# A change to a kernel

A Trainium2 kernel in Tile. Each change is traced through the code before it is run; then its result is given, and at the end why.

## The inputs

From the reference program:

~~~python
D_MODEL = 1024
BATCH = 1
SEQ = 512
DEPTH = 1
HEAD_DIM = 64
NSA_HEADS = 6
NSA_KV_HEADS = 2
NSA_GROUP = NSA_HEADS // NSA_KV_HEADS
RWKV_HEADS = 4
MOBA_HEADS = 6
D_NSA = NSA_HEADS * HEAD_DIM
D_NSA_KV = NSA_KV_HEADS * HEAD_DIM
D_RWKV = RWKV_HEADS * HEAD_DIM
D_MOBA = MOBA_HEADS * HEAD_DIM
D_MIX = D_NSA + D_RWKV + D_MOBA
CMP_LEN = 32
CMP_STRIDE = 16
CMP_HIDDEN = 256
SLC_BLOCK = 64
SLC_TOPK = 16
WINDOW = 512
N_BRANCH = 3
RW_DECAY_LORA = 32
RW_AAA_LORA = 32
RW_GATE_LORA = 64
RW_DECAY_SCALE = 0.606531
RW_LN_EPS = 64e-5
MOBA_BLOCK = 256
MOBA_TOPK = 3
D_FF = 2816
CONV_WIDTH = 3
Q_CHUNK = 128
NORM_EPS = 1e-6
BIG = 1e9
N_IN_NSA = D_NSA + 6 * D_NSA_KV + NSA_HEADS * N_BRANCH
N_IN_RWKV = 3 * D_RWKV + RW_DECAY_LORA + RW_AAA_LORA + RW_GATE_LORA
N_IN_MOBA = 3 * D_MOBA
N_IN = N_IN_NSA + N_IN_RWKV + N_IN_MOBA
kernel_name = 'hymba_nsa_rwkv7_moba_convglu'
_first_inputs = setup_inputs
_narrow_inputs = setup_inputs
~~~

The reference program's inputs, by name, type and shape:

~~~text
x: float32 [1, 512, 1024]
attn_norm: float32 [1, 1024]
w_in: float32 [1, 1024, 3218]
nsa_cmp_pos: float32 [1, 2, 32, 64]
nsa_cmp_w1: float32 [1, 2, 2048, 256]
nsa_cmp_w2: float32 [1, 2, 256, 64]
nsa_out_gain: float32 [1, 384]
rw_mu: float32 [1, 896]
rw_w0: float32 [1, 256]
rw_w2: float32 [1, 32, 256]
rw_a0: float32 [1, 256]
rw_a2: float32 [1, 32, 256]
rw_g2: float32 [1, 64, 256]
rw_k_k: float32 [1, 256]
rw_k_a: float32 [1, 256]
rw_r_k: float32 [1, 4, 64]
rw_lnx_w: float32 [1, 256]
rw_lnx_b: float32 [1, 256]
moba_out_gain: float32 [1, 384]
w_out: float32 [1, 1024, 1024]
ffn_norm: float32 [1, 1024]
ffn_w_in: float32 [1, 1024, 5632]
ffn_conv_w: float32 [1, 3, 2816]
ffn_conv_b: float32 [1, 2816]
ffn_w_out: float32 [1, 2816, 1024]
final_norm: float32 [1024]
~~~

## The kernel

This version passes the check below. Parts that the changes do not touch are left out, as marked.

~~~python
from contextlib import ExitStack
import numpy as np
import concourse.bass as bass
import concourse.tile as tile
from concourse import mybir
from concourse._compat import with_exitstack
import concourse._compat as _compat
def _quiet(msg, *args, **kwargs):
    pass
_compat.warn_once_per_call_stack = _quiet
_compat.log.warn_once_per_call_stack = _quiet
try:
    bass.log.warn_once_per_call_stack = _quiet
# ... lines 14 to 19 stand in the diff
OP = mybir.AluOpType
AX = mybir.AxisListType
S, D, KT, NT = 512, 1024, 8, 4
FF, NJ = 2816, 22
CH, NCH = 64, 8
# ... lines 25 to 36 left out
NCOLS = _n
CST = {}
_n = 0
for _name, _w in (("ident", 128), ("cmask", 512), ("armask", 128), ("offmask", 64), ("i64", 64),
                  ("bones", 128), ("cadd", 128), ("cmul", 128)):
# ... lines 42 to 54 stand in the diff
    sb = ctx.enter_context(tc.tile_pool(name="sb", bufs=1))
    ps = ctx.enter_context(tc.tile_pool(name="ps", bufs=1, space=bass.MemoryType.PSUM))
    dr = ctx.enter_context(tc.tile_pool(name="dr", bufs=2, space=bass.MemoryType.DRAM))
    def mark(label):
        MARKS.append((label, nc.cur_bb.bb.instructions[-1].name))
    def dump(name, ap):
        if dbg and name in dbg:
            sp.dma_start(dbg[name], ap)
    PB = {"mm": 2, "s": 2, "pt": 1, "ot": 1, "rw": 2}
    def bank(tag, name=None):
# ... lines 65 to 84 stand in the diff
    cstt = sb.tile([128, NCST], F32, name="cstt")
    lorat = sb.tile([128, 256], F32, name="lorat")
# ... lines 87 to 89 left out
    ident = con("ident")
    ones = sb.tile([128, 1], F32, name="ones")
    pool.memset(ones, 1.0)
    mhalf = sb.tile([128, 8], F32, name="mhalf")
    pool.memset(mhalf, -0.5)
    scanm = sb.tile([128, 512], F32, name="scanm")
    pool.memset(scanm, 1.0)
    pool.memset(scanm[:, 0:512:64], 0.0)
    omka = sb.tile([128, 2], F32, name="omka")
    rcol = sb.tile([128, 4], F32, name="rcol")
    wcnt = [0]
    def wunit(raw, w, dve_lo=True):
        hi = sb.tile([128, 512], F32R, name="whi", tag="whi", bufs=4)
        lo = sb.tile([128, 512], F32R, name="wlo", tag="wlo", bufs=4)
# ... lines 104 to 107 left out
    def wload(src, w=1024):
        raw = sb.tile([128, 1024], F32, name="wraw", tag="wraw", bufs=2)
        sp.dma_start(raw[:, :w], src)
        return raw
    def wtiles(src, n=8):
        raw = wload(src, n * 128)
        got = []
        for u in range(0, n, 4):
            m = min(4, n - u)
            hi, lo = wunit(raw[:, u * 128:(u + m) * 128], m * 128)
            for i in range(m):
                got.append((hi[:, i * 128:(i + 1) * 128], lo[:, i * 128:(i + 1) * 128]))
        return got
    def mm3(o, a, b, first, last):
        (ah, al), (bh, bl) = a, b
        pe.matmul(o, ah, bh, start=first, stop=False)
        pe.matmul(o, ah, bl, start=False, stop=False)
# ... lines 125 to 142 stand in the diff
        for t in range(NT):
            pe.matmul(p[:, t:t + 1], acc_t[:, t * 128:(t + 1) * 128], ones, start=True, stop=True)
        ms = sm("ms", 4)
        dve.tensor_scalar(ms, p[:, 0:4], 1.0 / D, EPS, op0=OP.mult, op1=OP.add)
        pool.tensor_tensor(rc, ms, mhalf[:, 0:4], op=OP.pow)
        pb = bank(tag, "rb")
        for t in range(NT):
            pe.matmul(pb[:, t * 128:(t + 1) * 128], rc[:, t:t + 1].to_broadcast([128, 128]), ident,
                      start=True, stop=True)
        rb = sb.tile([128, 512], F32, name="rstdb", tag="rstdb", bufs=1)
        act.copy(rb, pb)
        return rb
    def proj_fm(i):
        p = bank("mm")
        w = wtiles(wA[i])
        for k in range(KT):
            mm3(p, w[k], (xh[k], xl[k]), k == 0, k == KT - 1)
        return p
    rstd_box = [None]
    def consts_late():
# ... lines 163 to 179 stand in the diff
        ch = lambda t: t.rearrange("p (c t) -> p c t", c=NCH)
        rbank = lambda: bank("rw" if p == 0 else "s", "rw")
        mark(f'rwpre{p}')
# ... lines 183 to 205 stand in the diff
            pe.matmul(pss[:, 2 * t:2 * t + 2], sq[:, t * 128:(t + 1) * 128], con("bones")[:, 0:128:64],
                      start=True, stop=True)
# ... lines 208 to 211 left out
        prn = rbank()
        for t in range(NT):
# ... lines 214 to 241 stand in the diff
        mark(f'rwG{p}')
        G = t8("G", (128, 4, 2, 2, 2, CH))
        for c0 in (0, 2):
            pbs = rbank(), rbank()
            for cc in (c0, c0 + 1):
                for j, src in ((0, bb), (1, kb)):
                    o = ((cc - c0) * 2 + j) * 128
                    for par, cp in ((0, 0), (1, 1), (0, 1), (1, 0)):
                        (r0, r1), (q0, q1) = R64[par], R64[cp]
# ... lines 251 to 262 stand in the diff
        s1 = dr.tile([128, 4, 2, CH], F32, name="s1")
        sp.dma_start(s1, G[:, :, :, 0, 0, :])
        NB = sb.tile([64, 16, 16], F32, name="NB", tag="NB", bufs=1)
        for i in range(8):
# ... lines 267 to 272 stand in the diff
        for kk in range(15, 0, -1):
            w = 16 - kk
            tmp = sb.tile([64, 16, 16], F32, name="stmp", tag="stmp", bufs=1)
# ... lines 276 to 284 stand in the diff
            s2 = dr.tile([64, 16, 16], F32, name="s2")
            sp.dma_start(s2, src)
            for i in range(8):
                par, b = divmod(i, 4)
                r0 = par * 64 + 16 * b
                sp.dma_start(ch(dst)[r0:r0 + 16, :, 16 * b:16 * b + 16],
                             s2[i * 8:(i + 1) * 8].rearrange("c i j -> i c j"))
        def tok(src):
            pb = rbank()
            for cc in range(4):
                pe.transpose(pb[:, cc * 128:(cc + 1) * 128], src[:, cc * 128:(cc + 1) * 128], ident)
            return pb
        def tt_(lhs, rhs, n=64):
            outs = []
            per = 512 // (2 * n)
            for c0 in range(0, 4, per):
# ... lines 301 to 306 left out
                outs.append(pb)
            return outs
        mark(f'rwtok{p}')
        TM = t8("TM", (128, 4, 512))
        TA = TM[:, 0:2, :].rearrange("p a n -> p (a n)").rearrange("p (c h a t) -> p c h a t", c=4, h=2, a=2)
# ... lines 312 to 338 stand in the diff
            for cc in range(4):
                for cp, par in ((0, 0), (1, 1), (0, 1), (1, 0)):
# ... lines 341 to 345 left out
        for cp, pb in enumerate(tf_([(lambda cc, h: MU[:, cc, h, 0, :], lambda cc, h: bt[:, cc, h, :])])):
            dve.tensor_tensor(CP(ZT, cp), pb, con("i64")[:, None, :].to_broadcast([128, 4, CH]), op=OP.add)
        for cp, pb in enumerate(tf_([(lambda cc, h: bt[:, cc, h, :], lambda cc, h: MU[:, cc, h, 1, :]),
                                     (lambda cc, h: kt[:, cc, h, :], lambda cc, h: vt[:, cc, h, :])])):
            dve.tensor_tensor(CP(W0, cp), pb, b3(eC[:, cp:8:2], CH), op=OP.mult)
# ... lines 351 to 359 stand in the diff
            sn = ch(Sall)[:, c, :]
# ... lines 361 to 366 stand in the diff
                o = (cc * 2 + par) * 64
# ... lines 368 to 375 stand in the diff
                c = 2 * cc + cp
                if c:
                    (r0, r1), (q0, q1) = R64[par], R64[cp]
                    pe.matmul(pbs[par][q0:q1, cc * 64:(cc + 1) * 64], ch(rT)[r0:r1, c, :], St[c][r0:r1], start=True, stop=True)
        for par in range(2):
            pb = pbs[par][:, 0:256].rearrange("p (c x) -> p c x", c=4)
# ... lines 382 to 409 stand in the diff
        res = []
        for lo, hi in ((0, 64), (64, 128)):
            t = q2("qt", dt=F32R)
            act.copy(t[lo:hi], P[lo:hi])
            dve.tensor_tensor(t[64 - lo:128 - lo], P[lo:hi], t[lo:hi].bitcast(F32), op=OP.subtract)
            res.append(t)
        return res
    def evac_k(p):
        P = q2("P")
        dve.tensor_tensor(P, p, rstd_box[0], op=OP.mult)
        kl = q2("kl", dt=F32R)
        res = []
        for lo, hi in ((0, 64), (64, 128)):
            t = q2("kk", dt=F32R)
            act.copy(t[lo:hi], P[lo:hi])
            act.copy(t[64 - lo:128 - lo], P[lo:hi])
            dve.tensor_tensor(kl[lo:hi], P[lo:hi], t[lo:hi].bitcast(F32), op=OP.subtract)
            res.append((t, kl, lo))
        return res
    def proj_v(w_ap, width, nh, gates=None):
        wt = []
        for u in range(4):
            raw = wload(w_ap[:, 2 * u * width:2 * (u + 1) * width], 2 * width)
            for i in range(2):
                hi = q2("vwh", (128, width), F32R)
                lo = q2("vwl", (128, width), F32R)
                r_ = raw[:, i * width:(i + 1) * width]
                act.copy(hi, r_)
                dve.tensor_tensor(lo, r_, hi.bitcast(F32), op=OP.subtract)
                wt.append((hi, lo))
        vv = [q2("vv", (128, NT, 2, 64), F32R) for _ in range(nh)]
        for t in range(NT):
            p = bank("mm")
            for k in range(KT):
                a = (xh[k][:, t * 128:(t + 1) * 128], xl[k][:, t * 128:(t + 1) * 128])
                mm3(p[:, 0:width], a, wt[k], k == 0, k == KT - 1)
            if gates is not None:
                act.activation(gates[:, t, :], p[:, nh * 64:nh * 64 + 18], AF.Sigmoid, scale=rcol[:, t:t + 1])
            for h in range(nh):
                src = p[:, h * 64:(h + 1) * 64]
                act.activation(vv[h][:, t, 0, :], src, AF.Identity, scale=rcol[:, t:t + 1])
# ... lines 451 to 456 stand in the diff
        pth = t8("pth", (128, 13, 128), F32R)
        ptl = t8("ptl", (128, 13, 128), F32R)
        for i in range(NT):
            n = (i + 1) * 128
            s_ = bank("s")
            qs = slice(i * 128, (i + 1) * 128)
            pe.matmul(s_[:, 0:n], qt[:, qs], kh[:, 0:n], start=True, stop=False)
            pe.matmul(s_[:, 0:n], qt[lo:hi, qs], kl[lo:hi, 0:n], start=False, stop=True)
            P = sb.tile([128, 512], F32, name="prob", tag="prob", bufs=3)
            m = sm("m", 1)
            dve.tensor_tensor_reduce(out=P[:, 0:n], in0=s_[:, 0:n], in1=con("cmask")[:, 512 - n:512], scale=1.0,
                                     scalar=3e38, op0=OP.add, op1=OP.min, accum_out=m)
            act.activation(P[:, 0:n], P[:, 0:n], AF.Exp, bias=m, scale=-1.0, accum_out=sums[:, i, par:par + 1])
            t_ = bank("pt")
            for b in range(i + 1):
                pe.transpose(t_[:, b * 128:(b + 1) * 128], P[:, b * 128:(b + 1) * 128], ident)
            src = t_[:, 0:n].rearrange("p (b q) -> p b q", q=128)
            act.copy(pth[:, i:i + 3 * i + 1:3, :], src)
            dve.tensor_tensor(ptl[:, i:i + 3 * i + 1:3, :], src, pth[:, i:i + 3 * i + 1:3, :].bitcast(F32), op=OP.subtract)
        o = bank("ot")
        for b in range(NT):
            w = vv[:, b].rearrange("p a d -> p (a d)")
# ... lines 479 to 485 stand in the diff
        o = bank(tag)
        for t in range(NT):
# ... lines 488 to 494 stand in the diff
        if r is not None:
            dve.tensor_tensor(ss, ss, r, op=OP.mult)
            dve.tensor_tensor(ss, ss, r, op=OP.mult)
        dve.tensor_scalar(ss, ss, 1.0 / 64, EPS, op0=OP.mult, op1=OP.add)
# ... lines 499 to 509 stand in the diff
    def compress(i_tile, kv):
        p = proj_fm(i_tile)
# ... lines 512 to 518 stand in the diff
            for g in range(2):
                lo, hi = g * 64, g * 64 + 64
                v = P[lo:hi, 16 * half:16 * half + 496].rearrange("p (n a) -> p a n", a=16)
                for par in range(2):
# ... lines 523 to 531 stand in the diff
            for v in range(2):
# ... lines 533 to 540 stand in the diff
        dve.tensor_tensor(hg, hd, hd, op=OP.mult)
# ... lines 542 to 545 left out
        pt_ = bank("ot")
        for t in range(2):
            pe.transpose(pt_[:, t * 64:(t + 1) * 64], hd[:, t * 128:(t + 1) * 128], ident[0:64, 0:64])
        hT = q2("hT", (128, 2, 64))
        act.mul(hT.rearrange("p a n -> p (a n)"), pt_[:, 0:128], 0.5)
        return hT
    def w2c(kv, t):
        o = COLS["w2"][0] + kv * 128 + t * 64
        return colt[:, o:o + 64]
    KC = sb.tile([128, 2, 2, 32], F32R, name="KC")
    Vbd = [sb.tile([64, 128], F32, name=f"Vbd{j}") for j in range(3)]
    def compress_k():
        hT = compress(T_KC, 0)
        p = bank("ot")
        for t in range(2):
            pe.matmul(p[0:64, 0:64], w2c(0, t), hT[:, t, :], start=t == 0, stop=t == 1)
        src = p[0:64, 0:64].rearrange("p (g n) -> p g n", g=2)
        act.copy(KC[0:64, :, 0, :], src)
        act.copy(KC[64:128, :, 0, :], src)
        for lo in (0, 64):
            dve.tensor_tensor(KC[lo:lo + 64, :, 1, :], src, KC[0:64, :, 0, :].bitcast(F32), op=OP.subtract)
    def compress_v():
        hT = compress(T_VC, 1)
        p = bank("ot")
        for a in range(2):
            for g in range(2):
                for t in range(2):
                    pe.matmul(p[a * 32:a * 32 + 32, g * 64:g * 64 + 64], hT[:, t, g * 32:g * 32 + 32], w2c(1, t),
                              start=t == 0, stop=t == 1)
        for j in range(3):
            pool.memset(Vbd[j], 0.0)
            for a in range(2):
                g = (2 * j + a) // 3
                act.copy(Vbd[j][a * 32:a * 32 + 32, a * 64:a * 64 + 64], p[a * 32:a * 32 + 32, g * 64:g * 64 + 64])
    def cmp_attention(qs, gates):
        PT = [q2("pct", (64, NT, 128)) for _ in range(3)]
        for i in range(NT):
            s_ = bank("s")
            for h in range(6):
# ... lines 585 to 591 stand in the diff
            m, z = sm("cm", 6), sm("cz", 6)
            dve.tensor_reduce(m, t, axis=AX.X, op=OP.min)
            dve.tensor_tensor(t, t, b3(m, 32), op=OP.subtract)
# ... lines 595 to 599 left out
            dve.tensor_tensor(z, z, gates[:, i, 0:18:3], op=OP.mult)
            dve.tensor_tensor(t, t, b3(z, 32), op=OP.mult)
            tp = bank("pt")
            for j in range(3):
                pe.transpose(tp[0:64, j * 128:(j + 1) * 128], t[:, 2 * j:2 * j + 2, :].rearrange("p h n -> p (h n)"), ident)
            for j in range(3):
# ... lines 606 to 641 stand in the diff
                head(qn[h], kk[h // 3], vn[(b - 1) * 2 + h // 3], OPt, par, sums)
            c = sm("coef", 8).rearrange("p (t h) -> p t h", h=2)
            dve.reciprocal(c, sums)
# ... lines 645 to 651 stand in the diff
        pool.tensor_tensor(ob[0], ob[0], ob[1], op=OP.add)
        oc = bank("ot")
        for i in range(NT):
            pe.matmul(oc[:, i * 128:(i + 1) * 128], PcT[j][:, i, :], Vbd[j], start=True, stop=True)
# ... lines 656 to 668 stand in the diff
        for k in range(k0, k1):
# ... lines 670 to 676 stand in the diff
            mark(f'moba{h}')
            head(mq[h], mk[h], mv[h], OPt, par, sums)
        r = sm("coef", 8)
        dve.reciprocal(r, sums.rearrange("p t h -> p (t h)"))
        oT[5 + j] = finish_pair(pair_tokens(OPt), col("moba_gain", j), r)
        dump(f"omoba{j}", oT[5 + j][0].bitcast(F32))
    x2 = []
    for dm in range(KT):
        mark(f'woutA{dm}')
        p = wout(dm, 0, 5)
        t, xr2 = q2("x2"), q2("xr2")
        sp.dma_start(xr2, xT[dm * 128:(dm + 1) * 128, :])
        dve.tensor_tensor(t, p, xr2, op=OP.add)
        x2.append(t)
    h2 = []
    acc2 = q2("acc2")
    for dm in range(KT):
# ... lines 694 to 700 left out
        if dm == 0:
            act.activation(acc2, x2[dm], AF.Square)
        else:
            sq = q2("sq2")
            act.activation(sq, x2[dm], AF.Square)
            dve.tensor_tensor(acc2, acc2, sq, op=OP.add)
        dump(f"x2_{dm}", x2[dm])
    acts = []
    rb2 = [None]
    def gate_up(j):
        mark(f'gu{j}')
        pu, pg = bank("s"), bank("mm")
        for s_, p in ((1, pg), (0, pu)):
            w = wtiles(wF[j, s_])
            for k in range(KT):
# ... lines 716 to 725 stand in the diff
        act.activation(c, c, AF.Silu)
        pool.tensor_tensor(c, c, rb2[0], op=OP.mult)
        dve.tensor_tensor(c, c, pu, op=OP.mult)
        if j < 8:
            if j % 2 == 0:
                acts8.append(t8("act8", (128, 4, 512), F32R))
# ... lines 732 to 738 stand in the diff
    acts8 = []
    ab = [bank("pt"), bank("ot"), bank("rw"), bank("rw")]
    def down(j, half, banks, w, tts=range(NT)):
        for t in tts:
            a = tuple(z[:, t * 128:(t + 1) * 128] for z in acts[j])
            mm3(banks[t], a, w, j == 0, j == NJ - 1)
    def w_down(j, half):
        raw = wload(wG[j][:, half * 512:(half + 1) * 512], 512)
        return wunit(raw[:, 0:512], 512)
    x2t = {}
    def x2_tokens():
        for half in range(2):
            for t in range(NT):
# ... lines 752 to 758 stand in the diff
    x2_tokens()
    for j in range(NJ):
        if j + 1 < NJ:
            gate_up(j + 1)
# ... lines 763 to 775 stand in the diff
    NR = 8
    ab2 = [bank("mm"), bank("mm"), bank("s"), bank("s")]
    for j in range(NJ - NR):
        mark(f'down2_{j}')
        down(j, 1, ab2, w_down(j, 1))
    mark('tail')
    wr = []
    for j in range(NJ - NR, NJ):
        raw = wload(wG[j][:, 512:1024], 512)
        hi, lo = xt("w2h"), xt("w2l")
        act.copy(hi, raw[:, 0:512])
        dve.tensor_tensor(lo, raw[:, 0:512], hi.bitcast(F32), op=OP.subtract)
        wr.append((hi, lo))
# ... lines 789 to 797 left out
        for half in range(2):
# ... lines 799 to 801 left out
def _constants():
    c = np.zeros((128, NCST), np.float32)
    p = np.arange(128)
    def put(name, a):
        o, w = CST[name]
        c[:, o:o + w] = a.reshape(128, w)
    put("ident", np.eye(128, dtype=np.float32))
    m = np.zeros((128, 512), np.float32)
    m[:, 384:] = np.where(np.arange(128)[None, :] > p[:, None], np.float32(BIGF), 0)
    put("cmask", m)
    s, t = (p % 64)[:, None], np.arange(64)[None, :]
    put("armask", np.stack([s < t, s <= t], 1).astype(np.float32))
    put("offmask", (s // 16 < t // 16).astype(np.float32))
    put("i64", (s == t).astype(np.float32))
    put("bones", (p[:, None] // 64 == p[None, :] // 64).astype(np.float32))
    n = np.arange(32)
    tok = np.arange(4)[None, :, None] * 128 + p[:, None, None]
    ok = (n * 16 + 31 <= tok) & (n < NCMP)
    put("cadd", np.where(ok, np.float32(0), np.float32(BIGF)))
    put("cmul", ok.astype(np.float32))
    return c
def _kt(w):
    k, n = w.shape
    return w.reshape(k // 128, 128, n).transpose(1, 0, 2)
def _layout(x, attn_norm, w_in, nsa_cmp_pos, nsa_cmp_w1, nsa_cmp_w2, nsa_out_gain, rw_mu, rw_w0, rw_w2, rw_a0,
            rw_a2, rw_g2, rw_k_k, rw_k_a, rw_r_k, rw_lnx_w, rw_lnx_b, moba_out_gain, w_out, ffn_norm, ffn_w_in,
            ffn_conv_w, ffn_conv_b, ffn_w_out, final_norm):
    cols = np.zeros((128, NCOLS), np.float32)
    def put(name, a):
        o, w = COLS[name]
        cols[:, o:o + w] = np.asarray(a).reshape(128, w)
    per = lambda v: np.asarray(v).reshape(-1, 128).T
# ... lines 834 to 838 left out
    ps = nsa_cmp_pos[0].reshape(2, 16, 2, 64).transpose(3, 0, 2, 1).reshape(64, 64)
    put("pos", np.concatenate([ps, ps], 0))
    put("w2", nsa_cmp_w2[0].reshape(2, 2, 128, 64).transpose(2, 0, 1, 3))
    w = w_in[0]
    ar = np.arange
    order = [ar(1170 + 128 * i, 1298 + 128 * i) for i in range(7)]
# ... lines 845 to 860 stand in the diff
    import concourse.bacc as _bacc
# ... lines 862 to 865 left out
    for name, a in host.items():
        arrays[f"in_{name}_dram"] = a
        args[name] = nc.dram_tensor(f"in_{name}_dram", a.shape, mybir.dt.from_np(a.dtype), kind="ExternalInput").ap()
    args["out"] = nc.dram_tensor("out_0_dram", (1, S, D), F32, kind="ExternalOutput").ap()
    with tile.TileContext(nc) as tc:
        hybrid_layer(tc, **args)
    r = _run(nc, [arrays], core_ids=[0])
    return r.results[0]["out_0_dram"]
~~~

## The check

Each version is built for the chip and then run in the instruction-level simulator with its race detector on. The run must end, and the outputs must be finite and agree with the reference within bounds. A version can fail by a data race, a semaphore race, a deadlock, NaN or inf, wrong values, a read of memory that it has not written, or a refusal by the build. The simulator fills memory that was never written with NaN and refuses most reads of bytes that still belong to an earlier tile. Tile gives a tile its slot at its first write; tiles of one tag take their slots in the order in which the code first writes them, while other ready work may be reordered; a deadlock over slots is found when the kernel is built.

## Change 1, to the kernel above

~~~diff
--- before.py
+++ after.py
@@ -14,6 +14,7 @@
 except Exception:
     pass
 MARKS = []
+N0, N1, LAG = 3, 3, 2
 F32 = mybir.dt.float32
 F32R = mybir.dt.float32r
 AF = mybir.ActivationFunctionType
@@ -42,13 +43,12 @@
     CST[_name] = (_n, _w)
     _n += _w
 NCST = _n
-T_R, T_K, T_V, T_LORA, T_KC, T_VC, T_Q, T_KS, T_KW, T_MQ, T_MK = 0, 2, 4, 6, 7, 8, 9, 12, 13, 14, 17
-N_FM = 20
-Q_BUFS = 44
+T_R, T_K, T_V, T_LORA, T_KC, T_VC, T_Q, T_KS, T_KW, T_MQ, T_MK, T_MV = 0, 2, 4, 6, 7, 8, 9, 12, 13, 14, 17, 20
+Q_BUFS, R_BUFS = 23, 22
 def b3(ap, n):
     return ap[:, :, None].to_broadcast([ap.shape[0], ap.shape[1], n])
 @with_exitstack
-def hybrid_layer(ctx: ExitStack, tc: tile.TileContext, xT, cst, cols, lora, fgain, wA, wVn, wVm, cw1,
+def hybrid_layer(ctx: ExitStack, tc: tile.TileContext, xT, cst, cols, lora, fgain, wA, wVn, cw1,
                  wO, wF, wG, out, dbg=None):
     nc = tc.nc
     act, dve, pool, pe, sp = nc.scalar, nc.vector, nc.gpsimd, nc.tensor, nc.sync
@@ -65,20 +65,29 @@
         return ps.tile([128, 512], F32, name=name or tag, tag="b_" + tag, bufs=PB[tag])
     def q2(name, shape=(128, 512), dt=F32):
         return sb.tile(list(shape), dt, name=name, tag="q", bufs=Q_BUFS)
+    def r2(name, shape=(128, 512), dt=F32):
+        return sb.tile(list(shape), dt, name=name, tag="rk", bufs=R_BUFS)
     def xt(name, dt=F32R):
         return sb.tile([128, 512], dt, name=name, tag="x", bufs=16)
+    xtn = xt
     def t8(name, shape, dt=F32):
         return sb.tile(list(shape), dt, name=name, tag="t8", bufs=4)
     def sm(name, n, tag="sm", bufs=12):
         return sb.tile([128, n], F32, name=name, tag=tag, bufs=bufs)
-    xr = []
-    for k in range(KT):
-        t = q2(f"xr{k}")
-        sp.dma_start(t, xT[k * 128:(k + 1) * 128, :])
-        xr.append(t)
-        if k == 0:
-            colt = sb.tile([128, NCOLS], F32, name="colt")
-            sp.dma_start(colt, cols)
+    xr = [r2(f"xr{k}") for k in range(KT)]
+    colt = sb.tile([128, NCOLS], F32, name="colt")
+    first = [T_LORA, T_R, T_K, T_V]
+    fraw = [t8("fraw", (128, 1024)) for _ in first]
+    def load_x(k):
+        sp.dma_start(xr[k], xT[k * 128:(k + 1) * 128, :])
+    load_x(0)
+    sp.dma_start(colt, cols)
+    sp.dma_start(fraw[0], wA[first[0]])
+    for i in range(1, 4):
+        load_x(2 * i - 1)
+        sp.dma_start(fraw[i], wA[first[i]])
+        load_x(2 * i)
+    load_x(7)
     def col(name, i=0):
         o = COLS[name][0] + i
         return colt[:, o:o + 1]
@@ -125,18 +134,32 @@
         pe.matmul(o, al, bh, start=False, stop=last)
     mark('norm')
     xh, xl = [], []
-    acc = q2("acc")
+    acc = r2("acc")
+    fw = [[] for _ in first]
+    def first_unit(i, u):
+        raw = fraw[i][:, u * 512:(u + 1) * 512]
+        hi, lo = q2("fwh", dt=F32R), q2("fwl", dt=F32R)
+        act.copy(hi, raw)
+        (pool if u else dve).tensor_tensor(lo, raw, hi.bitcast(F32), op=OP.subtract)
+        fw[i] += [(hi[:, j * 128:(j + 1) * 128], lo[:, j * 128:(j + 1) * 128]) for j in range(4)]
     for k in range(KT):
         h, l = xt("xh"), xt("xl")
         act.activation(h, xr[k], AF.Identity, scale=col("attn_norm", k))
         dve.scalar_tensor_tensor(l, xr[k], col("attn_norm", k), h.bitcast(F32), op0=OP.mult, op1=OP.subtract)
         xh.append(h)
         xl.append(l)
+        if k % 2 == 0:
+            first_unit(k // 2, 0)
+        else:
+            first_unit(k // 2, 1)
         if k == 0:
             act.activation(acc, xr[k], AF.Square)
         else:
-            sq = q2("sq")
-            act.activation(sq, xr[k], AF.Square)
+            sq = r2("sq")
+            if k % 2:
+                pool.tensor_tensor(sq, xr[k], xr[k], op=OP.mult)
+            else:
+                act.activation(sq, xr[k], AF.Square)
             dve.tensor_tensor(acc, acc, sq, op=OP.add)
     def rstd_tokens(acc_t, rc, tag):
         p = bank(tag, "rs")
@@ -163,17 +186,16 @@
         sp.dma_start(cstt, cst)
         sp.dma_start(lorat, lora)
         dve.tensor_scalar(omka, colt[:, COLS["k_a"][0]:COLS["k_a"][0] + 2], -1.0, 1.0, op0=OP.mult, op1=OP.add)
-    def rw_in(i):
+    def rw_in(i, p=None):
         mark(f'rwproj{i}')
-        p = proj_fm(i)
-        if rstd_box[0] is None:
-            rstd_box[0] = rstd_tokens(acc, rcol, "rw")
-        ex = q2("ex", (128, 513))
+        if p is None:
+            p = proj_fm(i)
+        ex = r2("ex", (128, 513))
         pool.memset(ex[:, 0:1], 0.0)
         dve.tensor_tensor(ex[:, 1:513], p, rstd_box[0], op=OP.mult)
-        d = q2("d")
+        d = r2("d")
         pool.tensor_tensor(d, ex[:, 0:512], ex[:, 1:513], op=OP.subtract)
-        o = q2("rwin")
+        o = r2("rwin")
         dve.scalar_tensor_tensor(o, d, col("mu", i), ex[:, 1:513], op0=OP.mult, op1=OP.add)
         return o
     def rw_pair(p, r, k, v, L):
@@ -183,23 +205,25 @@
         cs0 = p * 128
         pw, pa = rbank(), rbank()
         pe.matmul(pw, lorat[0:32, cs0:cs0 + 128], L[0:32], start=True, stop=True)
-        sg = q2("sg")
+        sg = r2("sg")
         act.activation(sg, pw, AF.Sigmoid, bias=col("w0", p))
         pe.matmul(pa, lorat[32:64, cs0:cs0 + 128], L[32:64], start=True, stop=True)
-        a = q2("a")
+        a = r2("a")
         act.activation(a, pa, AF.Sigmoid, bias=col("a0", p))
         pg = rbank()
         pe.matmul(pg, lorat[64:128, cs0:cs0 + 128], L[64:128], start=True, stop=True)
-        g = q2("g")
+        g = r2("g")
         act.copy(g, pg)
-        cs = q2("cs")
+        yield
+        cs = r2("cs")
         dve.tensor_tensor_scan(cs, scanm, sg, 0.0, op0=OP.mult, op1=OP.add)
-        E = q2("E", (128, NCH, CH + 1))
+        E = r2("E", (128, NCH, CH + 1))
         pool.memset(E[:, :, 0:1], 1.0)
         act.activation(E[:, :, 1:CH + 1], ch(cs), AF.Exp, scale=-DECAY)
-        Ei = q2("Ei")
+        Ei = r2("Ei")
         act.activation(Ei, cs, AF.Exp, scale=DECAY)
-        sq = q2("ksq")
+        yield
+        sq = r2("ksq")
         act.activation(sq, k, AF.Square, scale=col("k_k", p))
         pss = rbank()
         for t in range(NT):
@@ -214,28 +238,32 @@
             rb = sb.tile([128, 2, 64], F32, name="rnb", tag="rnb", bufs=2)
             dve.tensor_copy(rb, b3(rn2[:, 2 * t:2 * t + 2], 64))
             pe.matmul(prn[:, t * 128:(t + 1) * 128], rb.rearrange("p a b -> p (a b)"), ident, start=True, stop=True)
-        kkn = q2("kkn")
+        yield
+        kkn = r2("kkn")
         dve.scalar_tensor_tensor(kkn, k, col("k_k", p), prn, op0=OP.mult, op1=OP.mult)
-        t1 = q2("t1")
+        t1 = r2("t1")
         dve.tensor_scalar(t1, a, col("k_a", p), omka[:, p:p + 1], op0=OP.mult, op1=OP.add)
-        k2 = q2("k2")
+        k2 = r2("k2")
         pool.tensor_tensor(k2, k, t1, op=OP.mult)
+        yield
         big = t8("abk", (128, 4, 512))
         AR = big[:, 0:2, :]
         bb, kb = big[:, 2, :], big[:, 3, :]
         dve.scalar_tensor_tensor(ch(AR[:, 0, :]), ch(kkn), -1.0, E[:, :, 0:CH], op0=OP.mult, op1=OP.mult)
         dve.tensor_tensor(ch(AR[:, 1, :]), ch(r), E[:, :, 1:CH + 1], op=OP.mult)
-        t2 = q2("t2")
+        yield
+        t2 = r2("t2")
         pool.tensor_tensor(t2, kkn, a, op=OP.mult)
         dve.tensor_tensor(bb, t2, Ei, op=OP.mult)
         dve.tensor_tensor(kb, k2, Ei, op=OP.mult)
         eC = sm("eC", 8)
         dve.tensor_copy(eC, E[:, :, CH])
-        rb_ = q2("rb_")
+        yield
+        rb_ = r2("rb_")
         dve.scalar_tensor_tensor(rb_, r, col("r_k", p), k2, op0=OP.mult, op1=OP.mult)
         pbn = rbank()
         pe.matmul(pbn, con("bones"), rb_, start=True, stop=True)
-        bv = q2("bv")
+        bv = r2("bv")
         dve.tensor_tensor(bv, pbn, v, op=OP.mult)
         R64 = ((0, 64), (64, 128))
         TS = lambda t: t.rearrange("p (c h x) -> p c h x", c=4, h=2)
@@ -251,12 +279,14 @@
                         c = 2 * cc + cp
                         pe.matmul(pbs[par][q0:q1, o:o + 128], src[r0:r1, c * 64:(c + 1) * 64],
                                   AR[r0:r1, :, c * 64:(c + 1) * 64], start=True, stop=True)
+            yield
             for par in range(2):
                 for k_ in range(2):
                     dve.tensor_tensor(G[:, c0 + k_, par].rearrange("p j a t -> p j (a t)"),
                                       pbs[par][:, k_ * 256:(k_ + 1) * 256].rearrange("p (j n) -> p j n", j=2),
                                       con("armask")[:, None, :].to_broadcast([128, 2, 128]), op=OP.mult)
-        R = q2("R")
+        yield
+        R = r2("R")
         for cc in range(4):
             pool.tensor_tensor(TS(R)[:, cc], G[:, cc, :, 0, 0, :], con("offmask")[:, None, :].to_broadcast([128, 2, CH]), op=OP.mult)
         mark(f'rwsub{p}')
@@ -267,6 +297,7 @@
             par, b = divmod(i, 4)
             r0 = par * 64 + 16 * b
             sp.dma_start(NB[i * 8:(i + 1) * 8], s1[r0:r0 + 16, :, :, 16 * b:16 * b + 16].rearrange("i c h j -> (c h) i j"))
+        yield
         X = sb.tile([64, 16, 16], F32, name="X", tag="X", bufs=1)
         pool.memset(X, 0.0)
         pool.memset(X.rearrange("p i j -> p (i j)")[:, 0:256:17], 1.0)
@@ -276,9 +307,11 @@
             dve.tensor_tensor(tmp[:, 0:kk, 0:w], NB[:, 0:kk, kk:kk + 1].to_broadcast([64, kk, w]),
                               X[:, kk:kk + 1, kk:16].to_broadcast([64, kk, w]), op=OP.mult)
             dve.tensor_tensor(X[:, 0:kk, kk:16], X[:, 0:kk, kk:16], tmp[:, 0:kk, 0:w], op=OP.add)
+        yield
         XX = sb.tile([64, 16, 16], F32, name="XX", tag="XX", bufs=1)
         dve.tensor_copy(XX, X.rearrange("p i j -> p j i"))
-        Dv, DvT = q2("Dv"), q2("DvT")
+        yield
+        Dv, DvT = r2("Dv"), r2("DvT")
         pool.memset(Dv, 0.0)
         pool.memset(DvT, 0.0)
         for src, dst in ((XX, DvT), (X, Dv)):
@@ -312,27 +345,34 @@
         MU = TM[:, 2:4, :].rearrange("p a n -> p (a n)").rearrange("p (c h a t) -> p c h a t", c=4, h=2, a=2)
         TAv, MUv = (z.rearrange("p c h a t -> p (c h) a t") for z in (TA, MU))
         act.copy(TAv[:, :, 0, :], ch(tok(AR[:, 0, :])))
-        bt, kt, vt = q2("bt"), q2("kt"), q2("vt")
+        yield
+        bt, kt, vt = r2("bt"), r2("kt"), r2("vt")
         act.copy(bt, tok(bb))
+        yield
         act.copy(kt, tok(kb))
         act.copy(vt, tok(v))
         bt, kt, vt = TS(bt), TS(kt), TS(vt)
+        yield
         pb, = tt_(lambda cc, h: G[:, cc, h, 1, 0, :], lambda cc, h: vt[:, cc, h, :])
         act.copy(TAv[:, :, 1, :], ch(pb))
         mark(f'rwinv{p}')
-        QT = q2("QT")
+        yield
+        QT = r2("QT")
         pb, = tt_(lambda cc, h: TS(R)[:, cc, h, :], lambda cc, h: TS(DvT)[:, cc, h, :])
         act.copy(QT, pb)
         Y = Dv
         for it in range(3):
-            Yn = q2("Y")
+            yield
+            Yn = r2("Y")
             pb, = tt_(lambda cc, h: TS(QT)[:, cc, h, :], lambda cc, h: TS(Y)[:, cc, h, :])
             dve.tensor_tensor(Yn, pb, Dv, op=OP.add)
             Y = Yn
+        yield
         for i, pb in enumerate(tt_(lambda cc, h: TS(Y)[:, cc, h, :], lambda cc, h: TA[:, cc, h], n=128)):
             act.copy(MU[:, 2 * i:2 * i + 2].rearrange("p c h a t -> p (c h a t)"), pb)
         mark(f'rwZ{p}')
-        ZT, W0, rT = q2("ZT"), q2("W0"), q2("rT")
+        yield
+        ZT, W0, rT = r2("ZT"), r2("W0"), r2("rT")
         CP = lambda t, cp: t.rearrange("p (c q x) -> p c q x", c=4, q=2)[:, :, cp, :]
         def tf_(terms):
             pbs = rbank(), rbank()
@@ -351,9 +391,11 @@
         for cp, pb in enumerate(tf_([(lambda cc, h: MU[:, cc, h, 0, :], lambda cc, h: G[:, cc, h, 0, 1, :])])):
             dve.tensor_tensor(CP(rT, cp), pb, CP(AR[:, 1, :], cp), op=OP.add)
         mark(f'rwchain{p}')
+        yield
         St = [None, ch(W0)[:, 0, :]]
-        Sall = q2("Sall")
+        Sall = r2("Sall")
         for c in range(1, NCH - 1):
+            yield
             pb = rbank()
             for r0, r1 in R64:
                 pe.matmul(pb[r0:r1, 0:64], ch(ZT)[r0:r1, c, :], St[c][r0:r1], start=True, stop=True)
@@ -361,6 +403,7 @@
             dve.scalar_tensor_tensor(sn, pb[:, 0:64], eC[:, c:c + 1], ch(W0)[:, c, :], op0=OP.mult, op1=OP.add)
             St.append(sn)
         mark(f'rwO{p}')
+        yield
         po = rbank()
         for cc in range(4):
             for par in range(2):
@@ -368,8 +411,9 @@
                 for j, rhs in ((0, MU[:, cc, par, 1, :]), (1, vt[:, cc, par, :])):
                     for q0, q1 in R64:
                         pe.matmul(po[q0:q1, o:o + 64], G[q0:q1, cc, par, j, 1, :], rhs[q0:q1], start=j == 0, stop=j == 1)
-        O = q2("O")
+        O = r2("O")
         act.copy(O, po)
+        yield
         pbs = rbank(), rbank()
         for cc in range(4):
             for par, cp in ((0, 0), (1, 1), (0, 1), (1, 0)):
@@ -382,28 +426,33 @@
             Ov = TS(O)[:, :, par, :]
             dve.tensor_tensor(Ov[64:128, 0:1], Ov[64:128, 0:1], pb[64:128, 0:1], op=OP.add)
             dve.tensor_tensor(Ov[:, 1:4], Ov[:, 1:4], pb[:, 1:4], op=OP.add)
+        yield
         mean, var, rs = sm("mean", 8), sm("var", 8), sm("rs", 8)
         dve.tensor_reduce(mean, ch(O), axis=AX.X, op=OP.add)
         dve.tensor_scalar(mean, mean, 1.0 / 64, None, op0=OP.mult)
-        cen = q2("cen")
+        yield
+        cen = r2("cen")
         dve.tensor_tensor(ch(cen), ch(O), b3(mean, CH), op=OP.subtract)
-        csq = q2("csq")
+        csq = r2("csq")
         act.activation(csq, cen, AF.Square)
+        yield
         dve.tensor_reduce(var, ch(csq), axis=AX.X, op=OP.add)
         dve.tensor_scalar(var, var, 1.0 / 64, LN_EPS, op0=OP.mult, op1=OP.add)
         pool.tensor_tensor(rs, var, mhalf, op=OP.pow)
-        on = q2("on")
+        yield
+        on = r2("on")
         dve.tensor_tensor(ch(on), ch(cen), b3(rs, CH), op=OP.mult)
         pt_ = tok(on)
-        y = q2("y")
+        yield
+        y = r2("y")
         act.activation(y, pt_, AF.Identity, scale=col("lnx_w", p), bias=col("lnx_b", p))
         pool.tensor_tensor(y, y, bv, op=OP.add)
-        o = q2("o")
+        o = r2("o")
         dve.tensor_tensor(o, y, g, op=OP.mult)
-        oh, ol = q2("oh", dt=F32R), q2("ol", dt=F32R)
+        oh, ol = r2("oh", dt=F32R), r2("ol", dt=F32R)
         act.copy(oh, o)
         dve.tensor_tensor(ol, o, oh.bitcast(F32), op=OP.subtract)
-        return oh, ol
+        oT[3 + p] = oh, ol
     def evac_q(p):
         P = q2("P")
         dve.scalar_tensor_tensor(P, p, -0.125, rstd_box[0], op0=OP.mult, op1=OP.mult)
@@ -451,6 +500,21 @@
                 dve.scalar_tensor_tensor(vv[h][:, t, 1, :], src, rcol[:, t:t + 1], vv[h][:, t, 0, :].bitcast(F32),
                                          op0=OP.mult, op1=OP.subtract)
         return vv
+    def proj_vt(i):
+        p = proj_fm(i)
+        P = q2("P")
+        dve.tensor_tensor(P, p, rstd_box[0], op=OP.mult)
+        pt_ = bank("mm")
+        for t in range(NT):
+            pe.transpose(pt_[:, t * 128:(t + 1) * 128], P[:, t * 128:(t + 1) * 128], ident)
+        src = pt_.rearrange("p (t h d) -> p t h d", t=NT, h=2)
+        vv = []
+        for h in range(2):
+            v = q2("vv", (128, NT, 2, 64), F32R)
+            act.copy(v[:, :, 0, :], src[:, :, h, :])
+            dve.tensor_tensor(v[:, :, 1, :], src[:, :, h, :], v[:, :, 0, :].bitcast(F32), op=OP.subtract)
+            vv.append(v)
+        return vv
     def head(qt, kk, vv, OP_, par, sums):
         kh, kl, lo = kk
         hi = lo + 64
@@ -479,7 +543,7 @@
             for j, t in ((0, pth), (1, ptl)):
                 pe.matmul(o[:, b * 128:512], w, t[:, 4 * b:3 * b + 4, :], start=b == 0 and j == 0,
                           stop=b == NT - 1 and j == 1)
-        tmp = q2("otmp")
+        tmp = r2("otmp")
         act.copy(tmp[0:64], o[64:128])
         dve.tensor_tensor(OP_[par * 64:par * 64 + 64, :], o[0:64], tmp[0:64], op=OP.add)
     def pair_tokens(OPt, tag="ot"):
@@ -488,7 +552,7 @@
             pe.transpose(o[:, t * 128:(t + 1) * 128], OPt[:, t * 128:(t + 1) * 128], ident)
         return o
     def finish_pair(src, gain_col, r=None):
-        sq = q2("sqo")
+        sq = r2("sqo")
         act.activation(sq, src, AF.Square)
         ss, c0 = sm("ss", 8), sm("c0", 8)
         dve.tensor_reduce(ss, sq.rearrange("p (h d) -> p h d", d=64), axis=AX.X, op=OP.add)
@@ -499,11 +563,11 @@
         pool.tensor_tensor(c0, ss, mhalf, op=OP.pow)
         if r is not None:
             dve.tensor_tensor(c0, c0, r, op=OP.mult)
-        on = q2("ono")
+        on = r2("ono")
         dve.tensor_tensor(on.rearrange("p (h d) -> p h d", d=64), src.rearrange("p (h d) -> p h d", d=64),
                           b3(c0, 64), op=OP.mult)
         pt_ = pair_tokens(on, "ot")
-        oh, ol = q2("oh", dt=F32R), q2("ol", dt=F32R)
+        oh, ol = (r2 if r is None else xtn)("oh", dt=F32R), (r2 if r is None else xtn)("ol", dt=F32R)
         act.activation(oh, pt_, AF.Identity, scale=gain_col)
         dve.scalar_tensor_tensor(ol, pt_, gain_col, oh.bitcast(F32), op0=OP.mult, op1=OP.subtract)
         return oh, ol
@@ -512,7 +576,7 @@
         P = q2("cP")
         dve.tensor_tensor(P, p, rstd_box[0], op=OP.mult)
         o0 = COLS["pos"][0] + kv * 32
-        bhl = t8("bhl", (128, 16, 128), F32R)
+        bhl = []
         for half in range(2):
             blk = q2("blk", (128, 8, 2, 32))
             pool.memset(blk[:, :, :, NCMP:32], 0.0)
@@ -523,9 +587,11 @@
                     pos = colt[lo:hi, o0 + par * 16 + half * 8:o0 + par * 16 + half * 8 + 8]
                     dve.tensor_tensor(blk[par * 64:par * 64 + 64, :, g, 0:NCMP], v[:, par:16:2, :], b3(pos, NCMP), op=OP.add)
             f = blk.rearrange("p a g n -> p a (g n)")
-            h = bhl[:, half * 8:half * 8 + 8]
-            act.copy(h[:, :, 0:64], f)
-            dve.tensor_tensor(h[:, :, 64:128], f, h[:, :, 0:64].bitcast(F32), op=OP.subtract)
+            for u in range(2):
+                h = q2("bhl", (128, 4, 128), F32R)
+                act.copy(h[:, :, 0:64], f[:, 4 * u:4 * u + 4])
+                dve.tensor_tensor(h[:, :, 64:128], f[:, 4 * u:4 * u + 4], h[:, :, 0:64].bitcast(F32), op=OP.subtract)
+                bhl.append(h)
         ph = bank("pt")
         for u in range(4):
             raw = wload(cw1[kv, :, u * 1024:(u + 1) * 1024])
@@ -533,8 +599,8 @@
                 hi, lo = wunit(raw[:, v * 512:(v + 1) * 512], 512)
                 for i in range(2):
                     tp = u * 4 + v * 2 + i
-                    pe.matmul(ph[:, 0:256], bhl[:, tp, :], hi[:, i * 256:(i + 1) * 256], start=tp == 0, stop=False)
-                    pe.matmul(ph[:, 0:256], bhl[:, tp, :], lo[:, i * 256:(i + 1) * 256], start=False, stop=tp == 15)
+                    pe.matmul(ph[:, 0:256], bhl[tp // 4][:, tp % 4, :], hi[:, i * 256:(i + 1) * 256], start=tp == 0, stop=False)
+                    pe.matmul(ph[:, 0:256], bhl[tp // 4][:, tp % 4, :], lo[:, i * 256:(i + 1) * 256], start=False, stop=tp == 15)
         hl, hd, hg = q2("hl", (64, 256)), q2("hd", (64, 256)), q2("hg", (64, 256))
         act.copy(hl, ph[64:128, 0:256])
         dve.tensor_tensor(hd, ph[0:64, 0:256], hl, op=OP.add)
@@ -585,7 +651,7 @@
                 pe.matmul(s_[:, h * 64:h * 64 + 64], qs[h][:, i * 128:(i + 1) * 128],
                           KC[:, h // 3].rearrange("p a n -> p (a n)"), start=True, stop=True)
             sv = s_[:, 0:384].rearrange("p (h a n) -> p h a n", h=6, a=2)
-            t = q2("ct", (128, 6, 32))
+            t = r2("ct", (128, 6, 32))
             ca, cm = con("cadd")[:, i * 32:(i + 1) * 32], con("cmul")[:, i * 32:(i + 1) * 32]
             dve.tensor_tensor(t, sv[:, :, 0, :], ca[:, None, :].to_broadcast([128, 6, 32]), op=OP.add)
             dve.tensor_tensor(t, t, sv[:, :, 1, :], op=OP.add)
@@ -606,36 +672,70 @@
                 act.copy(PT[j][:, i, :], tp[0:64, j * 128:(j + 1) * 128])
         return PT
     consts_late()
-    L = rw_in(T_LORA)
+    oT = [None] * 8
+    fb = [bank("mm"), bank("mm"), bank("pt"), bank("ot")]
+    mark('first')
+    for k in range(KT):
+        for i in range(4):
+            mm3(fb[i], fw[i][k], (xh[k], xl[k]), k == 0, k == KT - 1)
+    rstd_box[0] = rstd_tokens(acc, rcol, "rw")
+    L = rw_in(T_LORA, fb[0])
     act.activation(L[0:32], L[0:32], AF.Tanh)
     act.activation(L[64:128], L[64:128], AF.Sigmoid)
-    o_rw = []
-    rin = [[rw_in(T_R + p), rw_in(T_K + p), rw_in(T_V + p)] for p in range(2)]
-    oT = [None] * 8
-    for p in range(2):
-        oT[3 + p] = rw_pair(p, *rin[p], L)
-        dump(f"orw{p}", oT[3 + p][0].bitcast(F32))
+    rin0 = [rw_in(T_R, fb[1]), rw_in(T_K, fb[2]), rw_in(T_V, fb[3])]
+    rin1 = []
+    def run(g, n):
+        for _ in range(n):
+            try:
+                next(g)
+            except StopIteration:
+                return True
+        return False
     gates = sb.tile([128, NT, 18], F32, name="gates")
-    mark('cmpk')
-    compress_k()
-    mark('cmpv')
-    compress_v()
-    qn = [None] * 6
-    for j in range(3):
+    qn, ks, kw, vn, mq, mk = [None] * 6, [], [], [], [], []
+    def f_q(j):
         mark(f'nq{j}')
         qn[j], qn[3 + j] = evac_q(proj_fm(T_Q + j))
-    mark('nk')
-    ks = evac_k(proj_fm(T_KS))
-    kw = evac_k(proj_fm(T_KW))
-    mark('nv')
-    vn = proj_v(wVn, 274, 4, gates)
+    def f_k(dst, t):
+        mark('nk')
+        dst += evac_k(proj_fm(t))
+    def f_ck():
+        mark('cmpk')
+        compress_k()
+    def f_cv():
+        mark('cmpv')
+        compress_v()
+    def f_vn():
+        mark('nv')
+        vn.extend(proj_v(wVn, 274, 4, gates))
+    fill = [lambda: rin1.append(rw_in(T_R + 1)), lambda: rin1.append(rw_in(T_K + 1)),
+            lambda: rin1.append(rw_in(T_V + 1)), f_vn, f_ck, f_cv, lambda: f_q(0), lambda: f_q(1), lambda: f_q(2),
+            lambda: f_k(ks, T_KS), lambda: f_k(kw, T_KW)]
+    g0, g1 = rw_pair(0, *rin0, L), None
+    d0 = d1 = False
+    nf = 0
+    while fill or not d0 or not d1:
+        if fill:
+            fill.pop(0)()
+            nf += 1
+            if nf == 3:
+                g1 = rw_pair(1, *rin1, L)
+        d0 = d0 or run(g0, N0)
+        if g1 is not None and nf >= 3 + LAG:
+            d1 = d1 or run(g1, N1)
+    for p in range(2):
+        dump(f"orw{p}", oT[3 + p][0].bitcast(F32))
     mark('cmpatt')
     PcT = cmp_attention(qn, gates)
+    def f_mqk(j):
+        mark(f'mqk{j}')
+        mq.extend(evac_q(proj_fm(T_MQ + j)))
+        mk.extend(evac_k(proj_fm(T_MK + j)))
     for j in range(3):
         mark(f'nsa{j}')
-        ob, cf = [], []
+        ob = []
         for b, kk in ((1, ks), (2, kw)):
-            OPt = q2("OPt")
+            OPt = r2("OPt")
             sums = sm("sums", 8, bufs=12).rearrange("p (t h) -> p t h", h=2)
             for par in range(2):
                 h = 2 * j + par
@@ -645,7 +745,7 @@
             o1 = 6 * j + b
             dve.tensor_tensor(c, c, gates[:, :, o1:o1 + 4:3], op=OP.mult)
             o = pair_tokens(OPt)
-            t = q2("ob")
+            t = r2("ob")
             dve.tensor_tensor(t.rearrange("p (h d) -> p h d", d=64), o.rearrange("p (h d) -> p h d", d=64),
                               b3(c.rearrange("p t h -> p (t h)"), 64), op=OP.mult)
             ob.append(t)
@@ -656,13 +756,11 @@
         dve.tensor_tensor(ob[0], ob[0], oc, op=OP.add)
         oT[j] = finish_pair(ob[0], col("nsa_gain", j))
         dump(f"onsa{j}", oT[j][0].bitcast(F32))
-    mq, mk = [], []
+        f_mqk(j)
+    mark('mv')
+    mv = []
     for j in range(3):
-        mark(f'mqk{j}')
-        mq += evac_q(proj_fm(T_MQ + j))
-        mk += evac_k(proj_fm(T_MK + j))
-    mark('mv')
-    mv = proj_v(wVm, 384, 6)
+        mv += proj_vt(T_MV + j)
     def wout(dm, k0, k1):
         p = bank("mm")
         w = wtiles(wO[dm][:, k0 * 128:k1 * 128], k1 - k0)
@@ -670,7 +768,7 @@
             mm3(p, w[k - k0], oT[k], k == k0, k == k1 - 1)
         return p
     for j in range(3):
-        OPt = q2("OPt")
+        OPt = r2("OPt")
         sums = sm("sums", 8, bufs=12).rearrange("p (t h) -> p t h", h=2)
         for par in range(2):
             h = 2 * j + par
@@ -716,10 +814,10 @@
                 mm3(p, w[k], h2[k], k == 0, k == KT - 1)
         if j == 0:
             rb2[0] = rstd_tokens(acc2, sb.tile([128, 4], F32, name="rcol2"), "ot")
-        ge = q2("ge", (128, 514))
+        ge = r2("ge", (128, 514))
         pool.memset(ge[:, 0:2], 0.0)
         dve.tensor_tensor(ge[:, 2:514], pg, rb2[0], op=OP.mult)
-        c = q2("cv")
+        c = r2("cv")
         act.activation(c, ge[:, 2:514], AF.Identity, scale=col("conv_w", 44 + j), bias=col("conv_b", j))
         dve.scalar_tensor_tensor(c, ge[:, 1:513], col("conv_w", 22 + j), c, op0=OP.mult, op1=OP.add)
         dve.scalar_tensor_tensor(c, ge[:, 0:512], col("conv_w", j), c, op0=OP.mult, op1=OP.add)
@@ -732,7 +830,7 @@
             b = acts8[-1]
             h, l = b[:, 2 * (j % 2), :], b[:, 2 * (j % 2) + 1, :]
         else:
-            h, l = q2("acth", dt=F32R), q2("actl", dt=F32R)
+            h, l = (q2 if j < 19 else r2)("acth", dt=F32R), (q2 if j < 19 else r2)("actl", dt=F32R)
         act.copy(h, c)
         dve.tensor_tensor(l, c, h.bitcast(F32), op=OP.subtract)
         acts.append((h, l))
@@ -752,7 +850,7 @@
                 p = bank("s")
                 for i in range(4):
                     pe.transpose(p[:, i * 128:(i + 1) * 128], x2[half * 4 + i][:, t * 128:(t + 1) * 128], ident)
-                o = q2("x2t")
+                o = r2("x2t")
                 act.copy(o, p)
                 x2t[t, half] = o
     gate_up(0)
@@ -763,13 +861,13 @@
         mark(f'down{j}')
         down(j, 0, ab, w_down(j, 0))
     ssum = [sm("ssum", 2, bufs=12) for _ in range(NT)]
-    fg = q2("fg0"), q2("fg1")
+    fg = xt("fg0", F32), xt("fg1", F32)
     for half in range(2):
         sp.dma_start(fg[half], fgain[:, half * 512:(half + 1) * 512].to_broadcast([128, 512]))
     def fin(t, half, p):
         y = x2t[t, half]
         dve.tensor_tensor(y, p, y, op=OP.add)
-        scr = q2("scr")
+        scr = r2("scr")
         act.activation(scr, y, AF.Square, accum_out=ssum[t][:, half:half + 1])
     for t in range(NT):
         fin(t, 0, ab[t])
@@ -845,16 +943,15 @@
     order += [ar(384, 512), ar(512, 640)]
     order += [np.concatenate([ar(64 * j, 64 * j + 64), ar(192 + 64 * j, 256 + 64 * j)]) for j in range(3)]
     order += [ar(640, 768), ar(896, 1024)]
-    order += [ar(2066 + 128 * j, 2194 + 128 * j) for j in range(6)]
+    order += [ar(2066 + 128 * j, 2194 + 128 * j) for j in range(9)]
     wA = np.stack([_kt(w[:, o]).reshape(128, 1024) for o in order])
     wVn = _kt(w[:, np.concatenate([ar(768, 896), ar(1024, 1170)])]).reshape(128, -1)
-    wVm = _kt(w[:, 2834:3218]).reshape(128, -1)
     cw1 = nsa_cmp_w1[0].reshape(2, 16, 128, 256).transpose(0, 2, 1, 3).reshape(2, 128, 4096)
     wO = w_out[0].reshape(8, 128, 8, 128).transpose(2, 1, 0, 3).reshape(8, 128, 1024)
     wF = ffn_w_in[0].reshape(8, 128, 2, NJ, 128).transpose(3, 2, 1, 0, 4).reshape(NJ, 2, 128, 1024)
     wG = ffn_w_out[0].reshape(NJ, 128, 1024)
     lora = np.concatenate([rw_w2[0], rw_a2[0], rw_g2[0]], 0)
-    d = dict(xT=x[0].T, cst=_constants(), cols=cols, lora=lora, fgain=final_norm[None], wA=wA, wVn=wVn, wVm=wVm,
+    d = dict(xT=x[0].T, cst=_constants(), cols=cols, lora=lora, fgain=final_norm[None], wA=wA, wVn=wVn,
              cw1=cw1, wO=wO, wF=wF, wG=wG)
     return {k: np.ascontiguousarray(v) for k, v in d.items()}
 def kernel(**inputs):
~~~

### Trace

1. The diff, in order.
- Constants: `N0, N1, LAG = 3, 3, 2`; `T_MV = 20`; `Q_BUFS, R_BUFS = 23, 22`; `wVm` leaves the signature.
- Pools: new tag "rk" through `r2`; `xtn = xt`; `xr` moves to "rk"; four `fraw` tiles in "t8"; new DMA order.
- Norm: `first_unit` fills 16 "q" tiles; odd `sq` goes to Pool.
- `rw_in` takes a bank; `rw_pair` becomes a generator on "rk" and stores `oT[3 + p]`.
- New `proj_vt` (two "mm" banks). `otmp`, `sqo`, `ono`, `ct`, `OPt`, `ob`, `ge`, `cv`, `x2t`, `scr` go to "rk"; `oh/ol` to "rk" or "x"; `bhl` to four "q" tiles.
- Driver: four-bank first projection, a fill list, two interleaved generators, `f_mqk(j)` inside the NSA loop.
- Tail: activations from j = 19 in "rk", `fg` in "x". Host: nine MoBA column tiles, no `wVm`.

2. Loads and first projection. `xr` is written in order 0,1,2,…,7, so tag order equals list order. `colt` is loaded before `act.activation(h, xr[k], ...)` in code. `first_unit(k // 2, 0 or 1)` appends four slices for u=0, then four for u=1, so `fw[i][k]` is k-tile k of `wA[first[i]]`, matching `_kt`. The Pool subtract reads and writes SBUF only. `fb` holds mm, mm, pt, ot: four separate banks. The four groups interleave over k, but the Trainium skill's PSUM page limits the clearing by a first matmul to its own bank, so no group loses its partial sum. `rstd_box[0]` is set before the first `rw_in`.

3. MoBA V. `order` has 7+2+3+2+9 = 23 entries; index 20 starts at 2066+768 = 2834, the first column of the old `wVm`. In `proj_vt`, feature-major `P` is transposed per token block, giving `(t h d)` along the free axis: 4·2·64 = 512. `src[:, :, h, :]` is [128,4,64], the shape of `v[:, :, 0, :]`. The subtract has one PSUM input and one SBUF input. Values are the same product scaled by rstd. Closed.

4. Compress. `h` is [128,4,128], filled from `f[:, 4*u:4*u+4]`; the list order is half·2+u, and `bhl[tp // 4][:, tp % 4, :]` takes tp = half·8+4u+i. Closed.

5. Generator schedule. There are 35 yields: 36 segments, 3 per trip. g0 does 1–3 in trip 1, 7–9 in trip 3, 22–24 in trip 8, 34–36 in trip 12. g1 is created at nf=3, first runs in trip 5 (nf=5), and ends in trip 16. `fill` has 11 entries; the while condition lasts until d1. `rin1` is complete in trip 3, before g1 exists. PSUM: `rbank` gives "rw" to p=0 and "s" to p=1; the fills use mm, pt and ot. `head` and `cmp_attention` take "s" only after the loop. No shared bank tag between the generators.

6. "t8" has 4 slots, and two pairs need 6. Order: g0 abk (seg 5), G (7), TM (13, trip 5), g1 abk (trip 6), g1 G (trip 7), g1 TM (trip 9). Does g1 G form a cycle? It waits for g0's abk, last read at `CP(AR[:, 1, :], cp)` in seg 22, trip 8. Seg 22 needs "rw" banks and new "rk" tiles ZT, W0, rT; the "rk" tiles before them are g1's `rb_` and `bv`, written without G. So seg 22 can run ahead. g1 TM waits for g0's TM or G, both last read by the `po` matmuls of seg 30. Those need MU, vt and an "rw" bank; Sall was allocated in trip 8, ahead of g1's Dv. `O` sits behind g1's `kt`/`vt` in "rk" order, yet TM and G are freed by the matmuls, not by the copy to `O`. No cycle.

7. "rk", 22 slots, in code order. Norm: 8 xr, acc, a few sq. Trip 2 peak: L, r, k, v, r1, k1, a, g, E, Ei, kkn, t1, k2 = 13. Trip 5: L, r1, k1, v1, g, bv, R, Dv, DvT, bt, kt, vt = 12, plus g1's sg, a, g (15), L freed, cs, E, sg freed, Ei = 16. Trip 6: g1's kkn, t1, k2 on top of 15 gives 18. Trip 9: about 16. Afterwards: 10 oh/ol plus OPt, ob, otmp, sqo, ono stays under 22. FFN: 8 x2t + 6 activations + ge/cv/scr, about 18. Fits.

8. "q", 23 slots. `f_vn`: 16 weights + 4 vv = 20, the 16 fw being dead. Before cmp attention: 4 vv + 6 qn + 6 keys = 16, and 3 pct makes 19. After j=0, two qn and one pct go: 16; `f_mqk(0)` peaks at 16+2+P+kl+2 = 22, leaving 21. After j=1, qn[2], qn[3], PcT[1], two group-0 keys and two vn go: 14, then 19. After NSA: 15; `proj_vt` reaches 15+4+1+2 = 22. FFN: j = 8..18 keeps 22. All within 23, though narrowly.

9. "x", 16 slots. `fg` (2) precedes `wr` (8 pairs = 16): 18 in all. Does the last pair deadlock? The final loop, lines 789 to 797, is left out. `down` writes `banks[t]`, and the four `ab2` banks are independent, so matmuls of every t on the first pair may run before t=0's last; that frees slots for the eighth pair if ready PE work is reordered. The six MoBA `oh/ol` tiles also live in "x" until the second output projection, whose lines 694 to 700 are left out. If `h2` is there too, a wait on slots is met because `wout` for later dm reads `oT` and not `h2`. No cycle shows in the printed lines.

10. Space. q+rk is 23·2048+22·2080 = 92864 B against 44·2080 = 91520 before: +1344. Visible rest: x 32768, t8 32768, wraw/whi/wlo 24576, cstt 5120, lorat 1024, scanm 2048, prob 6144, rstdb 2048, rnb 1024, NB/X/XX/stmp 4096, KC and Vbd 2048, and about 2600 for small tiles including an estimated `colt`. The total is near 209100 B against about 208 KiB. It fits, with under 4 KiB to spare; some declarations are unseen.

11. Other tags. "sm" (12) holds two eC, the four `ssum` and short-lived columns. NB, X, XX and stmp with one slot: g0 uses them in trips 4–5, g1 in trips 8–9. The single rstdb slot is rewritten by `gate_up(0)` after `proj_vt` has read it. `oT` exists before any generator body runs, and `cf` has no printed use.

12. Weighing. No wrong index, illegal operand or unwritten read was found. The riskiest places are "t8" at g1's `G`, closed by the seg 22 read of `AR[:, 1, :]` that needs nothing of g1's G, and `fg` plus `wr` in "x", which rests on the separate `ab2` banks and unseen lines. The forecast is a pass; a slot deadlock is the first alternative.

Verdict before the run: it passes the check (chance of passing: 75 in 100).

### Result

The version passed the check.

## Why change 1 passed

A near version deadlocked:

~~~text
DeadlockException: Deadlock detected!
Tile mm_1885 (needed by I-1886, InstMatmult from kernel.py::133) is waiting for a slot of tag 'b_mm' of pool 'ps' (bufs=2); all of that tag's slots are held by mm_1817, mm_1851.
Tile wraw_2667 (needed by I-2668, InstDMACopy from kernel.py::120) is waiting for a slot of tag 'wraw' (without tag= or offset=, a tile's tag is its name) of pool 'sb' (bufs=2); all of that tag's slots are held by wraw_1793, wraw_1803.
[cut]
~~~

From that version to this one (the hunks that bear on the fault; 3 others are left out):

~~~diff
--- before.py
+++ after.py
@@ -501,4 +500,19 @@
                 dve.scalar_tensor_tensor(vv[h][:, t, 1, :], src, rcol[:, t:t + 1], vv[h][:, t, 0, :].bitcast(F32),
                                          op0=OP.mult, op1=OP.subtract)
+        return vv
+    def proj_vt(i):
+        p = proj_fm(i)
+        P = q2("P")
+        dve.tensor_tensor(P, p, rstd_box[0], op=OP.mult)
+        pt_ = bank("mm")
+        for t in range(NT):
+            pe.transpose(pt_[:, t * 128:(t + 1) * 128], P[:, t * 128:(t + 1) * 128], ident)
+        src = pt_.rearrange("p (t h d) -> p t h d", t=NT, h=2)
+        vv = []
+        for h in range(2):
+            v = q2("vv", (128, NT, 2, 64), F32R)
+            act.copy(v[:, :, 0, :], src[:, :, h, :])
+            dve.tensor_tensor(v[:, :, 1, :], src[:, :, h, :], v[:, :, 0, :].bitcast(F32), op=OP.subtract)
+            vv.append(v)
         return vv
     def head(qt, kk, vv, OP_, par, sums):
@@ -696,6 +710,6 @@
         vn.extend(proj_v(wVn, 274, 4, gates))
     fill = [lambda: rin1.append(rw_in(T_R + 1)), lambda: rin1.append(rw_in(T_K + 1)),
-            lambda: rin1.append(rw_in(T_V + 1)), f_ck, f_cv, lambda: f_q(0), lambda: f_q(1), lambda: f_q(2),
-            lambda: f_k(ks, T_KS), lambda: f_k(kw, T_KW), f_vn]
+            lambda: rin1.append(rw_in(T_V + 1)), f_vn, f_ck, f_cv, lambda: f_q(0), lambda: f_q(1), lambda: f_q(2),
+            lambda: f_k(ks, T_KS), lambda: f_k(kw, T_KW)]
     g0, g1 = rw_pair(0, *rin0, L), None
     d0 = d1 = False
@@ -745,5 +759,7 @@
         f_mqk(j)
     mark('mv')
-    mv = proj_v(wVm, 384, 6)
+    mv = []
+    for j in range(3):
+        mv += proj_vt(T_MV + j)
     def wout(dm, k0, k1):
         p = bank("mm")
~~~

It most easily breaks in tag "q": 23 slots against `proj_v`, which keeps eight `vwh`/`vwl` pairs, 16 tiles, until its last `t`, because every `t` reads every `wt[k]`.

In the near version `f_vn` came last in `fill`. By then six `qn` tiles and six key tiles (two `t` and one `kl` per `evac_k`) were live and awaited the heads: 12 + 16 = 28 > 23. Eleven free slots hold five pairs and one `vwh`.

The message fits that call. `wraw_1793` and `wraw_1803` stand ten ids apart, one `proj_v` load with its two pairs. `mm_1817`, `mm_1851` and `mm_1885` stand 34 apart: one bank, 24 matmuls, one gate activation and eight evacuations, the four-head call. The raws wait for "q", the matmuls for weights, a third bank for "mm". The message cut prints no "q" line, so that link comes from the code.

Here `f_vn` stands before `f_ck` and every `f_q`, so it meets 16 + 4 = 20. The `mv = proj_v(wVm, 384, 6)` call would have met 15 + 16 = 31 (not run). `proj_vt` peaks at 15 + 4 + 1 + 2 = 22. The deciding rule, 23 slots each held to its last read, comes from the code and the builder's message.

On a chip. No chip run of this version is shown, and a pass in the simulator leaves that open.

The trace in hindsight. The forecast was right. Step 8 decided it: its counts of 20, 19, 22, 21, 14, 19 and 22 all recount against `Q_BUFS` of 23. Steps 5 and 6 also recount: 35 yields, 36 segments, g1 ending in trip 16.

Step 9 left 18 "x" tiles against 16 open, resting on left-out lines and on possible reordering; the pass settles that no slot deadlock arises there, not which mechanism prevented it. Step 10's total included an estimated `colt` and unseen declarations; the build settles that it fits. Step 12 ranked "t8" and "x" as riskiest, while the near version broke in "q", which step 8 had closed.

To carry over. When a change shrinks a tag's slots and reorders work that uses it, count at each `proj_v`-like call the tiles still awaiting later readers plus all weights held until its last loop trip.
